# A change to a kernel

A Trainium2 kernel in Tile. Each change is traced through the code before it is run; then its result is given, and at the end why.

## The inputs

From the reference program:

~~~python
D_MODEL = 1024
BATCH = 1
SEQ = 1024
DEPTH = 2
GDN_HEADS = 4
GDN_DK = 128
GDN_DV = 128
GDN_CHUNK = 64
CONV_K = 4
MLA_HEADS = 8
MLA_Q_LORA = 384
MLA_KV_LORA = 256
MLA_NOPE = 128
MLA_ROPE = 64
MLA_DV = 128
ROPE_THETA = 10000.0
Q_BLOCK = 128
LRU_WIDTH = 512
LRU_BLOCKS = 8
LRU_BW = LRU_WIDTH // LRU_BLOCKS
RG_C = 8.0
RMS_EPS = 1e-6
L2_EPS = 1e-6
GDN_WIDTH = GDN_HEADS * GDN_DV
MLA_WIDTH = MLA_HEADS * MLA_DV
MIX_WIDTH = GDN_WIDTH + MLA_WIDTH + LRU_WIDTH
MLA_QK = MLA_NOPE + MLA_ROPE
IN_SPLITS = (GDN_HEADS * GDN_DK, GDN_HEADS * GDN_DK, GDN_WIDTH, GDN_HEADS, GDN_HEADS, GDN_WIDTH,
             MLA_Q_LORA, MLA_KV_LORA, MLA_ROPE, MLA_WIDTH,
             LRU_WIDTH, LRU_WIDTH)
IN_WIDTH = sum(IN_SPLITS)
kernel_name = "hybrid_gdn_mla_rglru_parallel_heads"
~~~

The reference program's inputs, by name, type and shape:

~~~text
x: float32 [1, 1024, 1024]
norm_gain: float32 [2, 1024]
w_in: float32 [2, 1024, 4808]
gdn_conv_w: float32 [2, 4, 1536]
gdn_a_log: float32 [2, 4]
gdn_dt_bias: float32 [2, 4]
gdn_out_norm: float32 [2, 128]
mla_q_norm: float32 [2, 384]
mla_w_uq: float32 [2, 384, 1536]
mla_kv_norm: float32 [2, 256]
mla_w_ukv: float32 [2, 256, 2048]
lru_conv_w: float32 [2, 4, 512]
lru_conv_b: float32 [2, 512]
lru_w_r: float32 [2, 8, 64, 64]
lru_b_r: float32 [2, 512]
lru_w_i: float32 [2, 8, 64, 64]
lru_b_i: float32 [2, 512]
lru_a_param: float32 [2, 512]
w_out: float32 [2, 2048, 1024]
final_norm: float32 [1024]
~~~

## The kernel

This version passes the check below. Parts that the changes do not touch are left out, as marked.

~~~python
import itertools
from contextlib import contextmanager
import numpy as np
import concourse.bass as bass
import concourse.tile as tile
from concourse import mybir
F32 = mybir.dt.float32
F32R = mybir.dt.float32r
AF = mybir.ActivationFunctionType
ALU = mybir.AluOpType
AX = mybir.AxisListType
T = 1024
DM = 1024
L = 2
H2 = 512
EPS = 1e-6
BIG = 1.0e30
C_NG = 0
C_GCONV = 8
C_LCONV = C_GCONV + 48
C_LCB = C_LCONV + 16
C_LBR = C_LCB + 4
C_LBI = C_LBR + 4
C_LAP = C_LBI + 4
C_QN = C_LAP + 4
C_KVN = C_QN + 3
C_ON = C_KVN + 2
C_ALOG = C_ON + 1
C_DTB = C_ALOG + 4
C_FN = C_DTB + 4
NPAR = C_FN + 8
K_ID = 0
K_U = 128
K_H0 = 256
K_H1 = 384
K_MA = 512
K_MT = 640
K_MZ = 768
K_CAUS = 896
K_ONE = 1024
NCON = 1152
MT_MISC = 0
MT_Q = 1
MT_K = 5
MT_V = 9
MT_GZ = 13
MT_MZ = 17
MT_LX = 25
MT_LZ = 29
MT_MQ = 33
MT_MKV = 36
NMT = 38
class Trunk:
    LOW = 20000
    PROJ = 0
    def __init__(self, tc, i, o):
        self.tc, self.nc, self.i, self.o = tc, tc.nc, i, o
    @contextmanager
    def prio(self, d):
        self.tc.cur_priority += d
        yield
        self.tc.cur_priority -= d
    def big(self):
        return self.pb.tile([128, T], F32, name="pbig", tag="pbig")
    def bank(self, tag):
        return self.ps.tile([128, H2], F32, name="ps" + tag, tag=tag)
    def act(self, out, in_, func, **kw):
        self.nc.scalar.activation(out, in_, func, **kw)
    def stt(self, out, in0, s, in1, op0, op1):
        self.nc.vector.scalar_tensor_tensor(out, in0, s, in1, op0, op1)
    def tt(self, out, a, b, op):
        self.nc.vector.tensor_tensor(out, a, b, op)
    def gts(self, out, a, s):
        self.nc.gpsimd.tensor_scalar(out, a, s, 1.0, ALU.mult, ALU.mult)
    def load_w(self, src, nk, cols):
        nc = self.nc
        n = nk * cols
        st = self.pw.tile([128, self.wn], F32, name="wst", tag="wst")
        nc.sync.dma_start(st[:, :n], src.rearrange("p k c -> p (k c)"))
        hi = self.pw.tile([128, self.wn], F32R, name="whi", tag="whi")
        lo = self.pw.tile([128, self.wn], F32R, name="wlo", tag="wlo")
        with self.prio(-self.LOW):
            if self.wn == 512:
                nc.scalar.copy(hi[:, :n], st[:, :n])
            else:
                nc.vector.tensor_copy(hi[:, :n], st[:, :n])
            nc.gpsimd.tensor_tensor(lo[:, :n], st[:, :n], hi[:, :n].bitcast(F32), ALU.subtract)
        return (hi[:, :n].rearrange("p (k c) -> p k c", k=nk),
                lo[:, :n].rearrange("p (k c) -> p k c", k=nk))
    def mm3(self, out, pairs):
        nc = self.nc
        n = len(pairs)
        for j, (ah, al, bh, bl) in enumerate(pairs):
            nc.tensor.matmul(out, ah, bh, start=(j == 0), stop=False)
            nc.tensor.matmul(out, ah, bl, start=False, stop=False)
            nc.tensor.matmul(out, al, bh, start=False, stop=(j == n - 1))
    def split(self, hi, lo, x, eng=None):
        self.nc.scalar.copy(hi, x)
        (eng or self.nc.vector).tensor_tensor(lo, x, hi.bitcast(F32), ALU.subtract)
    def in_tile(self, l, m):
        hi, lo = self.load_w(self.i["w_in"][l, m], 8, 128)
        p = self.big()
        with self.prio(self.LOW):
            for n in range(2):
                s = slice(n * H2, (n + 1) * H2)
                self.mm3(p[:, s], [(hi[:, k], lo[:, k], self.hh[k][:, s], self.hl[k][:, s]) for k in range(8)])
        return p
    def conv(self, y, p, w, bias=None):
        if bias is None:
            self.act(y, p, AF.Copy, scale=w[:, 3:4])
        else:
            self.act(y, p, AF.Identity, scale=w[:, 3:4], bias=bias)
        for d in (1, 2, 3):
            self.stt(y[:, d:], p[:, : T - d], w[:, 3 - d : 4 - d], y[:, d:], ALU.mult, ALU.add)
    def silu2(self, out, z):
        self.act(out, z, AF.Tanh, scale=0.5)
        self.stt(out, out, 1.0, z, ALU.add, ALU.mult)
    def c4(self, name):
        return self.pa.tile([128, T], F32, name=name, tag="c4", bufs=4)
    def newton(self, r, x):
        self.tt(x, x, r, ALU.mult)
        self.tt(x, x, r, ALU.mult)
        self.nc.vector.tensor_scalar(x, x, -0.5, 1.5, ALU.mult, ALU.add)
        self.tt(r, r, x, ALU.mult)
    def add_squares(self, alloc, acc, x, eng):
        sq = alloc("sq")
        self.act(sq, x, AF.Square)
        if acc is None:
            return sq
        eng.tensor_tensor(acc, acc, sq, ALU.add)
        return acc
    def rms_bcast(self, alloc, acc, n, ch, tag, fine=False):
        nc = self.nc
        r = alloc("rb")
# ... lines 135 to 145 left out
    def norm_half(self, alloc, xs, acc, n, gain, tag):
        r = self.rms_bcast(alloc, acc, H2, DM, tag)
        s = slice(n * H2, (n + 1) * H2)
        for k in range(8):
            h = alloc("hf")
            self.stt(h, xs[k], gain[:, k : k + 1], r, ALU.mult, ALU.mult)
            self.split(self.hh[k][:, s], self.hl[k][:, s], h)
    def new_h(self):
        self.hh = [self.ph.tile([128, T], F32R, name="h", tag="h") for _ in range(8)]
        self.hl = [self.ph.tile([128, T], F32R, name="h", tag="h") for _ in range(8)]
    def gates(self, l):
# ... lines 157 to 161 left out
        gt = pa.tile([128, 8, 64], F32, name="gt")
# ... lines 163 to 167 left out
        beta = pa.tile([128, 8, 4], F32, name="beta")
        self.act(beta, gt[:, :, 0:4], AF.Tanh, scale=0.5)
        nc.vector.tensor_scalar(beta, beta, 0.5, 0.5, ALU.mult, ALU.add)
        x1 = pa.tile([128, 8, 4], F32, name="x1")
        self.tt(x1, gt[:, :, 32:36], b3(par[:, C_DTB : C_DTB + 4]), ALU.add)
        na = pa.tile([128, 4], F32, name="na")
        self.act(na, par[:, C_ALOG : C_ALOG + 4], AF.Exp)
        sp = pa.tile([128, 8, 4], F32, name="sp")
        self.softplus(sp, x1, "gsp", [128, 8, 4])
        g = pa.tile([128, 8, 4], F32, name="g")
        self.stt(g, sp, -1.0, b3(na), ALU.mult, ALU.mult)
        gf = g.rearrange("p a b -> p (a b)")
        pc = self.bank("pr")
# ... lines 181 to 183 left out
        gs = pa.tile([128, 96], F32, name="gs")
        nc.vector.tensor_copy(gs, pc[:, :96])
        gc = gs[:, 0:32]
        ge = pa.tile([128, 96], F32, name="ge")
        self.act(ge, gs, AF.Exp)
        dec = pa.tile([128, 32], F32, name="dec")
# ... lines 190 to 194 left out
    def softplus(self, out, x, tag, shape):
        t = self.pg.tile(shape, F32, name="spt", tag=tag)
        self.act(t, x, AF.Abs)
        self.act(t, t, AF.Exp, scale=-1.0)
        self.act(t, t, AF.Ln, bias=1.0)
        self.stt(out, x, 0.0, t, ALU.max, ALU.add)
    def gdn_qkv(self, l, pr, kind, hd, P):
# ... lines 202 to 204 left out
        y = pa.tile([128, T], F32, name="kT", tag="kT", bufs=2) if kind == 1 else self.c4("y")
        c0 = C_GCONV + (kind * 4 + h) * 4
        with self.prio(-self.LOW):
# ... lines 208 to 214 left out
            wq = pa.tile([128, 8, 256], F32, name="wq", tag="wq", bufs=2)
# ... lines 216 to 225 left out
    def gdn_new(self):
        return {"kT": [], "vT": [], "wq": [], "ktok": [], "vtok": [], "attn": [], "u": {}, "kd": {},
                "sq": self.pa.tile([128, 8, 2], F32, name="sqk", tag="sqk", bufs=2)}
    def combos(self, q):
        return [(c, 2 * q + c // 2, c % 2, slice(c * 128, c * 128 + 128)) for c in range(4)]
    def gdn_tok(self, pr, P):
        nc, pa = self.nc, self.pa
        sk = pa.tile([128, 16], F32, name="sk", tag="sk", bufs=2)
        for q in range(4):
            for src, dst in (("kT", "ktok"), ("vT", "vtok")):
# ... lines 236 to 238 left out
                kt = pa.tile([128, H2], F32, name=dst, tag="kv2", bufs=8)
                nc.scalar.copy(kt, pk)
                P[dst].append(kt)
                if src == "kT":
                    j = pa.tile([128, 128], F32, name="junk", tag="junk", bufs=1)
                    for c, u, hd, cs in self.combos(q):
                        self.act(j, kt[:, cs], AF.Square, accum_out=sk[:, q * 4 + c : q * 4 + c + 1])
        sm = lambda n: pa.tile([128, 16], F32, name=n, tag=n, bufs=2)
# ... lines 247 to 260 left out
    def gdn_pre(self, pr, P, q):
        nc, pa, con = self.nc, self.pa, self.con
        ea = pa.tile([128, H2], F32, name="ea", tag="w1", bufs=1)
        et = pa.tile([128, H2], F32, name="et", tag="w2", bufs=1)
# ... lines 265 to 281 left out
        a = pa.tile([128, H2], F32, name="a", tag="am", bufs=2)
        for c, u, hd, cs in self.combos(q):
            self.stt(a[:, cs], pk[:, cs], P["nbr2"][:, q * 4 + c : q * 4 + c + 1], ea[:, cs], ALU.mult, ALU.mult)
        nc.sync.dma_start(self.dn[pr][:, q * H2 : (q + 1) * H2], a)
        pq = self.bank("pr")
        for c, u, hd, cs in self.combos(q):
            nc.tensor.matmul(pq[:, cs], P["kT"][hd][:, u * 128 : u * 128 + 128], P["wq"][hd][:, u, 64:192], start=True, stop=True)
        at = pa.tile([128, H2], F32, name="at", tag="attn", bufs=4)
        self.tt(at, pq, et, ALU.mult)
        P["attn"].append(at)
    def blocks(self, dram, b):
        return bass.AP(dram.tensor, dram.offset + b * (32 * 2048 + 32), [[128, 16], [2048, 32], [1, 32]])
    def gdn_inverse(self, pr):
        nc, pa = self.nc, self.pa
        nn = pa.tile([128, 32, 32], F32, name="inv", tag="inv", bufs=1)
        tmp = pa.tile([64, 256], F32, name="itmp", tag="itmp", bufs=1)
        n, nt = nn[0:64], nn[64:128]
        for b in range(4):
            nc.sync.dma_start(n[16 * b : 16 * b + 16], self.blocks(self.dn[pr], b))
        nc.vector.memset(n.rearrange("p i j -> p (i j)")[:, 0::33], 1.0)
        for k in range(1, 31):
# ... lines 303 to 308 left out
        for b in range(4):
            nc.sync.dma_start(self.blocks(self.dn[pr], b), n[16 * b : 16 * b + 16])
            nc.sync.dma_start(self.blocks(self.dz[pr], b), nt[16 * b : 16 * b + 16])
    def gdn_prep(self, pr, P, q):
        nc, pa, con = self.nc, self.pa, self.con
        qs = slice(q * H2, (q + 1) * H2)
        M = pa.tile([128, H2], F32, name="mt", tag="am", bufs=2)
        nc.sync.dma_start(M, self.dn[pr][:, qs])
        TT = pa.tile([128, H2], F32, name="tq", tag="tmat", bufs=1)
        nc.sync.dma_start(TT, self.dz[pr][:, qs])
        bv = pa.tile([128, H2], F32, name="bv", tag="bv", bufs=1)
        bk = pa.tile([128, H2], F32, name="bk", tag="bk", bufs=1)
        kd = pa.tile([128, H2], F32, name="kd", tag="kd", bufs=2)
        for c, u, hd, cs in self.combos(q):
# ... lines 323 to 326 left out
            self.gts(kd[:, cs], P["ktok"][q][:, cs], self.dec[:, gj : gj + 1])
        pz = self.bank("pr")
        for c, u, hd, cs in self.combos(q):
            nc.tensor.matmul(pz[:, cs], M[:, cs], TT[:, cs], start=True, stop=True)
        z = pa.tile([128, H2], F32, name="z", tag="w1", bufs=1)
        q4 = lambda ap: ap.rearrange("p (c j) -> p c j", c=4)
        self.tt(q4(z), q4(pz), con[:, K_MZ : K_MZ + 128].unsqueeze(1).to_broadcast([128, 4, 128]), ALU.mult)
        py = self.bank("pr")
        for c, u, hd, cs in self.combos(q):
            nc.tensor.matmul(py[:, cs], M[:, cs], z[:, cs], start=True, stop=True)
        tf = pa.tile([128, H2], F32, name="tf", tag="w2", bufs=1)
        self.tt(tf, py, TT, ALU.add)
        pw = self.bank("pr")
        for c, u, hd, cs in self.combos(q):
            nc.tensor.matmul(pw[:, cs], bk[:, cs], tf[:, cs], start=True, stop=True)
        for hd in range(2):
            base = P["wq"][hd][:, 2 * q : 2 * q + 2, 0:64]
            dst = bass.AP(base.tensor, base.offset, [list(base.ap[0]), list(base.ap[1]), [192, 2], [1, 64]])
            nc.scalar.copy(dst, pw.rearrange("p (u h c j) -> p u h c j", u=2, h=2, c=2)[:, :, hd])
        pu = self.bank("pr")
        for c, u, hd, cs in self.combos(q):
            nc.tensor.matmul(pu[:, cs], tf[:, cs], bv[:, cs], start=True, stop=True)
        uu = pa.tile([128, H2], F32, name="uu", tag="uu", bufs=2)
        nc.scalar.copy(uu, pu)
        P["u"][q], P["kd"][q] = uu, kd
    def gdn_scan(self, pr, P, q):
        nc, pa = self.nc, self.pa
        if q == 0:
            P["S"] = [pa.tile([128, 128], F32, name="S", tag="S", bufs=4) for _ in range(2)]
# ... lines 356 to 359 left out
        for ul in range(2):
            u = 2 * q + ul
            vn = pa.tile([128, 256], F32, name="vn", tag="vn", bufs=2)
            oq = pa.tile([128, 256], F32, name="qs", tag="qs", bufs=2)
            for par in range(2):
                r0 = 64 * par
                mine, other = slice(r0, r0 + 64), slice(64 - r0, 128 - r0)
                pS = self.bank("sc")
                pD = self.bank("sc")
                hs = [(hd, slice(hd * 128, hd * 128 + 128), u * 4 + 2 * pr + hd) for hd in range(2)]
                for hd, cs, gj in hs:
                    nc.tensor.matmul(pS[:, cs], P["wq"][hd][:, u, 128 * par : 128 * par + 128], S[hd], start=True, stop=True)
                self.tt(vn[mine, :], uu[mine, ul * 256 : ul * 256 + 256], pS[mine, :256], ALU.subtract)
                for hd, cs, gj in hs:
                    cq = slice((ul * 2 + hd) * 128, (ul * 2 + hd) * 128 + 128)
                    nc.tensor.matmul(pD[:, cs], kd[mine, cq], vn[mine, cs], start=True, stop=True)
                for hd, cs, gj in hs:
                    self.stt(S[hd], S[hd], self.egl[:, 32 * par + gj : 32 * par + gj + 1], pD[:, cs], ALU.mult, ALU.add)
                nc.scalar.copy(oq[mine, :], pS[other, 0:256])
            pO = self.bank("pr")
            for hd in range(2):
                cs = slice(hd * 128, hd * 128 + 128)
                cq = slice((ul * 2 + hd) * 128, (ul * 2 + hd) * 128 + 128)
                nc.tensor.matmul(pO[:, cs], P["attn"][q][:, cq], vn[:, cs], start=True, stop=True)
            for hd in range(2):
                cs = slice(hd * 128, hd * 128 + 128)
                cq = slice((ul * 2 + hd) * 128, (ul * 2 + hd) * 128 + 128)
                gj = u * 4 + 2 * pr + hd
                self.stt(o[:, cq], oq[:, cs], self.eg[:, gj : gj + 1], pO[:, cs], ALU.mult, ALU.add)
    def gdn_norm(self, pr, P):
        nc, pa = self.nc, self.pa
        jk = pa.tile([128, 128], F32, name="junk", tag="junk", bufs=1)
        ms = pa.tile([128, 16], F32, name="ms", tag="ms", bufs=2)
# ... lines 393 to 399 left out
        for q in range(4):
            o = P["attn"][q]
            for c, u, hd, cs in self.combos(q):
                self.gts(o[:, cs], o[:, cs], ms[:, 4 * q + c : 4 * q + c + 1])
            pt = self.bank("pr")
            for c, u, hd, cs in self.combos(q):
                j = hd * 256 + (c // 2) * 128
                nc.tensor.transpose(pt[:, j : j + 128], o[:, cs], self.ident)
            gz = pa.tile([128, H2], F32, name="gzh", tag="gzh", bufs=2)
            for hd in range(2):
# ... lines 410 to 413 left out
    def gate_split(self, p, scal, z, oh, ol):
        f = self.pf.tile([128, H2], F32, name="of", tag="of", bufs=2)
        self.stt(f, p, scal, z, ALU.mult, ALU.mult)
        self.split(oh, ol, f, self.nc.gpsimd)
    def gate_tile(self, l, m, dst):
        p = self.in_tile(l, m)
        z = self.c4("z")
        with self.prio(-self.LOW):
            self.silu2(z, p)
        self.nc.sync.dma_start(dst, z)
    def lru_params(self, l):
        nc, par = self.nc, self.par
        c8 = self.pg.tile([128, 4], F32, name="c8")
        n = self.pg.tile([128, 4], F32, name="nlap")
        nc.vector.tensor_scalar(n, par[:, C_LAP : C_LAP + 4], -1.0, None, ALU.mult)
        self.softplus(c8, n, "lsp", [128, 4])
        c8n = self.pg.tile([128, 4], F32, name="c8n")
        nc.vector.tensor_scalar(c8n, c8, -8.0, None, ALU.mult)
        nc.vector.tensor_scalar(c8, c8, 8.0, None, ALU.mult)
        self.c8, self.c8n = c8, c8n
    def lru(self, l):
        nc, pa, par = self.nc, self.pa, self.par
        st, res = [], []
        for m in range(4):
            p = self.in_tile(l, MT_LX + m)
            u = pa.tile([128, T], F32, name="u", tag="lu", bufs=4)
            with self.prio(-self.LOW):
                self.conv(u, p, par[:, C_LCONV + 4 * m : C_LCONV + 4 * m + 4], bias=par[:, C_LCB + m : C_LCB + m + 1])
            uh = pa.tile([128, T], F32R, name="uh", tag="uh", bufs=1)
            ul = pa.tile([128, T], F32R, name="ul", tag="ul", bufs=1)
            self.split(uh, ul, u, nc.gpsimd)
            hi, lo = self.load_w(self.i["w_lru"][l, m], 2, 128)
            gt = []
            for k in range(2):
                t = pa.tile([128, T], F32, name="lg", tag=("lr", "li")[k], bufs=4)
                cb = (C_LBR, C_LBI)[k] + m
                for n in range(2):
                    s = slice(n * H2, (n + 1) * H2)
                    pg = self.bank("sc")
                    self.mm3(pg, [(hi[:, k], lo[:, k], uh[:, s], ul[:, s])])
                    self.act(t[:, s], pg, AF.Sigmoid, bias=par[:, cb : cb + 1])
                gt.append(t)
            r, ii = gt
            self.tt(u, u, ii, ALU.mult)
            th = ii
            self.act(th, r, AF.Tanh, scale=self.c8[:, m : m + 1])
            st.append((u, r, th))
        for m in range(4):
            u, a, th = st[m]
            self.act(a, a, AF.Exp, scale=self.c8n[:, m : m + 1])
            a2 = pa.tile([128, T], F32, name="a2", tag="lt", bufs=2)
            self.act(a2, a, AF.Square)
            self.stt(th, a2, 1.0, th, ALU.add, ALU.mult)
        for m in range(4):
            u, a, th = st[m]
            self.act(th, th, AF.Sqrt)
            self.tt(u, u, th, ALU.mult)
            nc.vector.tensor_tensor_scan(th, a, u, 0.0, ALU.mult, ALU.add)
        for m in range(4):
            p = self.in_tile(l, MT_LZ + m)
            z = pa.tile([128, T], F32, name="lz", tag="lt", bufs=2)
            with self.prio(-self.LOW):
                self.silu2(z, p)
            oh = pa.tile([128, T], F32R, name="oh", tag="lo", bufs=8)
            ol = pa.tile([128, T], F32R, name="ol", tag="lo", bufs=8)
            for n in range(2):
                s = slice(n * H2, (n + 1) * H2)
                self.gate_split(st[m][2][:, s], 0.5, z[:, s], oh[:, s], ol[:, s])
            res.append((oh, ol))
        oa = []
        for h in range(4):
            f = pa.tile([128, T], F32, name="oaf", tag="li", bufs=4)
            nc.sync.dma_start(f, self.oad[h])
            oh = pa.tile([128, T], F32R, name="oah", tag="lu", bufs=4)
            ol = pa.tile([128, T], F32R, name="oal", tag="lr", bufs=4)
            self.split(oh, ol, f, nc.gpsimd)
            oa.append((oh, ol))
        return oa + res
    def lat_q(self, l):
        nc, par = self.nc, self.par
        acc = None
        for m in range(3):
            p = self.in_tile(l, MT_MQ + m)
            f = self.c4("mqf")
            with self.prio(-self.LOW):
                self.act(f, p, AF.Copy, scale=par[:, C_QN + m : C_QN + m + 1])
                nc.sync.dma_start(self.latd[m], f)
                acc = self.add_squares(self.c4, acc, p, nc.gpsimd)
            yield
        pq = self.bank("pr")
        for t in range(8):
            nc.tensor.matmul(pq[:, t : t + 1], acc[:, t * 128 : t * 128 + 128], self.con[:, K_ONE : K_ONE + 1], start=True, stop=True)
        ms = self.pg.tile([128, 8], F32, name="msq")
        sq = self.pg.tile([128, 8], F32, name="scq")
# ... lines 508 to 510 left out
        self.newton(sq, ms)
        nc.vector.tensor_scalar(sq, sq, 192.0 ** -0.5, None, ALU.mult)
        self.scq = sq
    def lat_kv(self, l):
        nc, par = self.nc, self.par
        raw, acc = [], None
        for m in range(2):
            p = self.in_tile(l, MT_MKV + m)
# ... lines 519 to 523 left out
            if m == 0:
                yield
        r = self.rms_bcast(self.c4, acc, T, 256, "pr", fine=True)
        for m in range(2):
            self.stt(raw[m], raw[m], par[:, C_KVN + m : C_KVN + m + 1], r, ALU.mult, ALU.mult)
            nc.sync.dma_start(self.latd[3 + m], raw[m])
        yield
    def split_latents(self):
        nc, lat = self.nc, self.ph
        self.mqs, self.mkvs = [], []
        for m in (3, 4, 0, 1, 2):
            f = lat.tile([128, T], F32, name="latf", tag="h")
            nc.sync.dma_start(f, self.latd[m])
            hi = lat.tile([128, T], F32R, name="lh", tag="h")
            lo = lat.tile([128, T], F32R, name="ll", tag="h")
            self.split(hi, lo, f, nc.gpsimd if m % 2 else None)
            (self.mqs if m < 3 else self.mkvs).append((hi, lo))
        cs = lat.tile([128, T], F32, name="cos", tag="h")
        sn = lat.tile([128, T], F32, name="sin", tag="h")
        nc.sync.dma_start(cs, self.i["rope"][0])
        nc.sync.dma_start(sn, self.i["rope"][1])
        self.cos, self.sin = cs, sn
        kx = lat.tile([128, T], F32, name="kx", tag="h")
        nc.sync.dma_start(kx[0:64], self.krd)
        kp = lat.tile([128, T], F32R, name="kp", tag="h")
        kl = lat.tile([128, T], F32R, name="kl", tag="h")
        for n in range(2):
            s = slice(n * H2, (n + 1) * H2)
            kr = self.rope(kx[0:64, s], 64, s)
            nc.scalar.copy(kp[0:64, s], kr)
            nc.scalar.copy(kp[64:128, s], kr)
            self.tt(kl[0:64, s], kr, kp[0:64, s].bitcast(F32), ALU.subtract)
        self.kp, self.kl = kp, kl
    SWAP = [j ^ 1 for j in range(32)]
    def rope(self, x, n, s):
        nc = self.nc
        w = self.ph.tile([128, 2, H2], F32, name="rw", tag="h")
        sw, rt = w[:n, 0], w[:n, 1]
        nc.vector.stream_shuffle(sw, x, self.SWAP)
        self.tt(rt, x, self.cos[:n, s], ALU.mult)
        nc.gpsimd.tensor_tensor(sw, sw, self.sin[:n, s], ALU.mult)
        nc.gpsimd.tensor_tensor(rt, rt, sw, ALU.add)
        return rt
    def halves(self, tag, bufs):
        return [self.pc.tile([128, H2], F32R, name=tag, tag=tag, bufs=bufs) for _ in range(2)]
    def attn_q_rope(self, l, pr, res):
        nc = self.nc
        hi, lo = self.load_w(self.i["w_uq"][l, 8 + pr], 3, 128)
        res.extend([self.halves("qr", 6), self.halves("qr", 6)])
        for n in range(2):
            s = slice(n * H2, (n + 1) * H2)
            p = self.bank("pj")
            with self.prio(self.PROJ):
                self.mm3(p, [(hi[:, k], lo[:, k], self.mqs[k][0][:, s], self.mqs[k][1][:, s]) for k in range(3)])
            y = self.rope(p, 128, s)
            for hd in range(2):
                src = y[64 * hd : 64 * hd + 64]
                q = res[hd][n]
                nc.scalar.copy(q[0:64], src)
                self.tt(q[64:128], src, q[0:64].bitcast(F32), ALU.subtract)
            yield
    def attn_proj(self, src, w, nk, tag, bufs, res):
        hi, lo = self.load_w(w, nk, 128)
        for n in range(2):
            s = slice(n * H2, (n + 1) * H2)
            h, lw = self.halves(tag, bufs)
            p = self.bank("pj")
            with self.prio(self.PROJ):
                self.mm3(p, [(hi[:, k], lo[:, k], src[k][0][:, s], src[k][1][:, s]) for k in range(nk)])
            with self.prio(-self.LOW):
                self.split(h, lw, p)
            res.append((h, lw))
            yield
    def attn_v(self, l, pr, V):
        hi, lo = self.load_w(self.i["w_uv"][l, pr], 2, 256)
        for b in range(4):
            p = self.bank("pj")
            for a in range(2):
                t = 2 * b + a
                ts = slice(t * 128, t * 128 + 128)
                with self.prio(self.PROJ):
                    self.mm3(p[:, a * 256 : a * 256 + 256],
                             [(self.mkvs[k][0][:, ts], self.mkvs[k][1][:, ts], hi[:, k], lo[:, k]) for k in range(2)])
            vh = self.pc.tile([128, H2], F32R, name="vh", tag="v", bufs=8)
            vl = self.pc.tile([128, H2], F32R, name="vl", tag="v", bufs=8)
            with self.prio(-self.LOW):
                self.split(vh, vl, p)
            V.append((vh, vl))
            yield
    def attn_scores(self, sb, q, qr, k, P):
        nc, pc, con = self.nc, self.pc, self.con
        qh, ql = q[sb]
        for qi in range(4):
            qb = sb * 4 + qi
            qs = slice(qi * 128, qi * 128 + 128)
            w = 128 * (qb + 1)
            pieces = [(0, w)] if w <= H2 else [(0, w // 2), (w // 2, w)]
            n = len(pieces)
            mx = pc.tile([128, 8], F32, name="mx", tag="mx", bufs=6)
            S = []
            for j, (k0, k1) in enumerate(pieces):
                ps = self.pb.tile([128, H2], F32, name="pS", tag="S")
                a = k0
                while a < k1:
                    e = min(k1, (a // H2 + 1) * H2)
                    kh, kl = k[a // H2]
                    ks = slice(a % H2, (e - 1) % H2 + 1)
                    out = ps[:, a - k0 : e - k0]
                    nc.tensor.matmul(out, qh[:, qs], kh[:, ks], start=True, stop=False)
                    nc.tensor.matmul(out, qh[:, qs], kl[:, ks], start=False, stop=False)
                    nc.tensor.matmul(out, ql[:, qs], kh[:, ks], start=False, stop=False)
                    nc.tensor.matmul(out, qr[sb][:, qs], self.kp[:, a:e], start=False, stop=False)
                    nc.tensor.matmul(out, qr[sb][0:64, qs], self.kl[0:64, a:e], start=False, stop=True)
                    a = e
                if j == n - 1:
                    dg = ps[:, k1 - k0 - 128 : k1 - k0]
                    self.tt(dg, dg, con[:, K_CAUS : K_CAUS + 128], ALU.add)
                S.append(ps[:, : k1 - k0])
                nc.vector.tensor_reduce(mx[:, j : j + 1], S[j], AX.X, ALU.max, negate=True)
            sc = self.scq[:, qb : qb + 1]
            if n == 2:
                self.stt(mx[:, 2:3], mx[:, 0:1], mx[:, 1:2], sc, ALU.min, ALU.mult)
            else:
                self.tt(mx[:, 2:3], mx[:, 0:1], sc, ALU.mult)
            pt = self.pp.tile([128, 512 * (sb + 1)], F32, name="P", tag=f"P{2 * (sb + 1)}", bufs=4)
            for j, (k0, k1) in enumerate(pieces):
                self.act(pt[:, k0:k1], S[j], AF.Exp, scale=sc, bias=mx[:, 2:3], accum_out=mx[:, 3 + j : 4 + j])
            if n == 2:
                self.tt(mx[:, 3:4], mx[:, 3:4], mx[:, 4:5], ALU.add)
            nc.vector.reciprocal(mx[:, 5:6], mx[:, 3:4])
            self.gts(pt[:, :w], pt[:, :w], mx[:, 5:6])
            P.append(pt)
            yield
    def attn_out(self, h, sb, P, V, oh, ol):
        nc, pc = self.nc, self.pc
        s = slice(sb * H2, (sb + 1) * H2)
        mz = pc.tile([128, H2], F32, name="mz", tag="mzh", bufs=1)
        nc.sync.dma_start(mz, self.mzd[h][:, s])
        po = self.bank("po")
        nkb = 4 * sb + 4
        for kb in range(nkb):
            q0 = max(0, kb - 4 * sb)
            tp = self.bank("tp")
            for qi in range(q0, 4):
                nc.tensor.transpose(tp[:, qi * 128 : qi * 128 + 128], P[qi][:, kb * 128 : kb * 128 + 128], self.ident)
            th = pc.tile([128, H2], F32R, name="pth", tag="pth", bufs=2)
            tl = pc.tile([128, H2], F32R, name="ptl", tag="ptl", bufs=2)
            w = slice(q0 * 128, H2)
            self.split(th[:, w], tl[:, w], tp[:, w])
            vh, vl = V[kb // 2]
            v0 = (kb % 2) * 256 + (h % 2) * 128
            vs = slice(v0, v0 + 128)
            nc.tensor.matmul(po[:, w], vh[:, vs], th[:, w], start=(kb == 0), stop=False)
            nc.tensor.matmul(po[:, w], vl[:, vs], th[:, w], start=False, stop=False)
            nc.tensor.matmul(po[:, w], vh[:, vs], tl[:, w], start=False, stop=(kb == nkb - 1))
            if kb < nkb - 1:
                yield
        self.gate_split(po, 0.5, mz, oh[:, s], ol[:, s])
    def out_tile(self, hi, lo, ops, n, tag, xt, xin, xout):
        nc = self.nc
        s = slice(n * H2, (n + 1) * H2)
        nc.sync.dma_start(xt, xin[:, s])
        p = self.bank(tag)
        with self.prio(self.OUTP):
            self.mm3(p, [(hi[:, k], lo[:, k], a[:, s], b[:, s]) for k, (a, b) in enumerate(ops)])
        with self.prio(-self.LOW):
            self.tt(xt, p, xt, ALU.add)
        if xout is not None:
            nc.sync.dma_start(xout[:, s], xt)
    def out_proj(self, wsrc, ops, xin, xout, tag):
        for m in range(8):
            hi, lo = self.load_w(wsrc[m], len(ops), 128)
            for n in range(2):
                xt = self.px.tile([128, H2], F32, name="xt", tag="xt")
                self.out_tile(hi, lo, ops, n, tag, xt, xin[m], xout[m])
                yield
    def out_proj_last(self, wsrc, ops, xin, xout, alloc):
        for n in range(2):
            xs, acc = [], None
            for m in range(8):
                hi, lo = self.load_w(wsrc[m], len(ops), 128)
                xt = self.pc.tile([128, H2], F32, name="xk", tag=("q", "qr")[n] if m < 6 else "k", bufs=6 if m < 6 else 8)
                self.out_tile(hi, lo, ops, n, "pj", xt, xin[m], xout and xout[m])
                with self.prio(-self.LOW):
                    acc = self.add_squares(alloc, acc, xt, (self.nc.gpsimd, self.nc.vector)[n])
                xs.append(xt)
            yield n, xs, acc
    def load_par(self, l):
        self.par = self.pg.tile([128, NPAR], F32, name="par", tag="par", bufs=2)
        self.nc.sync.dma_start(self.par, self.i["par"][l])
    def build(self):
        tc, nc, i = self.tc, self.nc, self.i
        PS = bass.MemoryType.PSUM
        DR = bass.MemoryType.DRAM
        sb = lambda name, bufs=1: tc.tile_pool(name=name, bufs=bufs, reuse_waits="tile")
        ps = lambda name, bufs: tc.tile_pool(name=name, bufs=bufs, space=PS, reuse_waits="tile")
        with sb("pk") as pk, sb("pg") as self.pg, sb("pf", 2) as self.pf, sb("ph", 16) as self.ph, \
                tc.tile_pool(name="pd", bufs=1, space=DR) as self.pd:
            self.con = pk.tile([128, NCON], F32, name="con")
            ep = pk.tile([128, 2], F32, name="ep")
# ... lines 724 to 726 left out
            dr = lambda name, p=128, n=T: self.pd.tile([p, n], F32, name=name)
# ... lines 728 to 735 left out
            with sb("p0") as p0, ps("ps0", 2) as self.ps:
                xs = []
                for n in range(2):
                    xs.append([p0.tile([128, H2], F32, name=f"x0_{n}_{k}") for k in range(8)])
                    for k in range(8):
                        nc.sync.dma_start(xs[n][k], i["x"][k][:, n * H2 : (n + 1) * H2])
                    if n == 0:
                        nc.sync.dma_start(self.con, i["con"])
                        self.ident = self.con[:, K_ID : K_ID + 128]
                        self.load_par(0)
                zz = p0.tile([128, H2], F32, name="zz")
# ... lines 747 to 750 left out
                al = lambda name: p0.tile([128, H2], F32, name=name, tag=name, bufs=6)
                for n in range(2):
                    acc = None
                    for k in range(8):
                        acc = self.add_squares(al, acc, xs[n][k], nc.vector)
                    self.norm_half(al, xs[n], acc, n, self.par[:, C_NG : C_NG + 8], "st")
            xin = [i["x"][k] for k in range(8)]
            for l in range(L):
                xd = [[dr(f"x_{l}_{g}_{m}") for m in range(8)] for g in range(5 if l < L - 1 else 4)]
                with sb(f"pw{l}", 2) as self.pw, ps(f"pb{l}", 2) as self.pb, ps(f"ps{l}", 2) as self.ps:
                    self.wn = 1024
                    with sb(f"pa{l}") as self.pa:
                        self.phase_a(l)
                    with sb(f"pl{l}") as self.pa, sb(f"px{l}", 3) as self.px:
                        for _ in self.out_proj(i["w_o1"][l], self.lru(l), xin, xd[0], "pr"):
                            pass
                with sb(f"pp{l}") as self.pp, sb(f"px{l}c", 2) as self.px, sb(f"pw{l}c", 2) as self.pw, \
                        sb(f"pc{l}") as self.pc, ps(f"pb{l}c", 3) as self.pb, ps(f"po{l}c", 1) as self.p1, \
                        ps(f"pj{l}c", 2) as self.pj, ps(f"pt{l}c", 2) as self.pt:
                    self.wn = 512
                    self.phase_c(l, xd)
                xin = xd[-1]
    def phase_a(self, l):
        self.OUTP = self.LOW
        self.onh = self.pg.tile([128, 1], F32, name="onh")
        self.nc.vector.tensor_scalar(self.onh, self.par[:, C_ON : C_ON + 1], 0.5, None, ALU.mult)
        self.gates(l)
        self.lru_params(l)
        def qkv(pr, P):
            for kind in (1, 2, 0):
                for hd in range(2):
                    self.gdn_qkv(l, pr, kind, hd, P)
                    yield
        def gate(ms, dst):
            for m, d in zip(ms, dst):
                self.gate_tile(l, m, d)
                yield
        P = [None, None]
        P[0] = self.gdn_new()
        for _ in qkv(0, P[0]):
            pass
        gz = [gate([MT_GZ + 2 * pr, MT_GZ + 2 * pr + 1], self.gzd[2 * pr : 2 * pr + 2]) for pr in range(2)]
        mz = gate([MT_MZ + h for h in range(8)], self.mzd)
        def fill0():
            yield from gz[0]
            yield from itertools.islice(mz, 8 - self.MZ1)
            P[1] = self.gdn_new()
            yield from qkv(1, P[1])
        def fill1():
            yield from self.lat_kv(l)
            yield from self.lat_q(l)
            yield from gz[1]
            yield from mz
        for pr, fill, n in ((0, fill0(), self.FILL[0]), (1, fill1(), self.FILL[1])):
            def go(k):
                for _ in range(k):
                    next(fill, None)
            Q = P[pr]
            self.gdn_tok(pr, Q)
            go(n[0])
            for q in range(4):
                self.gdn_pre(pr, Q, q)
                go(n[1])
            self.gdn_inverse(pr)
            go(n[2])
            self.gdn_prep(pr, Q, 0)
            go(n[3])
            for q in range(4):
                if q < 3:
                    self.gdn_prep(pr, Q, q + 1)
                self.gdn_scan(pr, Q, q)
                go(n[4])
            self.gdn_norm(pr, Q)
            go(99)
    MZ1 = 4
    FILL = ((1, 1, 2, 0, 1), (1, 0, 3, 0, 2))
    def phase_c(self, l, xd):
        nc, i = self.nc, self.i
        pools = {"tp": self.pt, "pj": self.pj, "po": self.p1}
        self.bank = lambda tag: pools[tag].tile([128, H2], F32, name="ps" + tag, tag=tag)
        self.OUTP = self.PROJ
        self.split_latents()
        al = lambda name: self.pc.tile([128, H2], F32, name=name, **{
            "sq": dict(tag="pth", bufs=2), "rb": dict(tag="mzh", bufs=1), "hf": dict(tag="v", bufs=8)}[name])
        q, k, qr, V, ops = ([[] for _ in range(9)] for _ in range(5))
        def proj_q(h):
            return self.attn_proj(self.mqs, i["w_uq"][l, h], 3, "q", 6, q[h])
        def proj_k(h):
            return self.attn_proj(self.mkvs, i["w_uk"][l, h], 2, "k", 8, k[h])
        def weave(*streams):
            at = sorted(((j + 0.5) / n, a) for a, (g, n) in enumerate(streams) for j in range(n))
            for _, a in at:
                next(streams[a][0], None)
            for g, n in streams:
                for _ in g:
                    pass
        def chain(*gens):
            for g in gens:
                yield from g
        for g in (proj_k(0), self.attn_q_rope(l, 0, qr[0]), proj_q(0)):
            for _ in g:
                pass
        pv, outp = iter(()), iter(())
        for h in range(8):
            pr = h // 2
            ops[h] = tuple(self.pc.tile([128, T], F32R, name="o", tag="ob", bufs=6) for _ in range(2))
            for sb in range(2):
                P = []
                sc = (self.attn_scores(sb, q[h], qr[pr][h % 2], k[h], P), 4)
                if h % 2 == 0 and sb == 0:
                    pj = (chain(self.attn_v(l, pr, V[pr]), proj_k(h + 1)), 6)
                elif h % 2 == 0:
                    if pr:
                        outp = self.out_proj(i["w_o2"][l, pr - 1], ops[h - 2 : h], xd[pr - 1], xd[pr], "pj")
                    pj = (chain(itertools.islice(outp, 8), proj_q(h + 1)), 10 if pr else 2)
                elif sb == 0:
                    pj = (outp, 8)
                elif h < 7:
                    pj = (chain(self.attn_q_rope(l, pr + 1, qr[pr + 1]), proj_q(h + 1), proj_k(h + 1)), 6)
                else:
                    pj = (iter(()), 0)
                weave(sc, (pv, 4 + 4 * (1 - sb)), pj)
                pv = self.attn_out(h, sb, P, V[pr], *ops[h])
        for _ in pv:
            pass
        if l < L - 1:
            self.load_par(l + 1)
            self.new_h()
            for n, xs, acc in self.out_proj_last(i["w_o2"][l, 3], ops[6:8], xd[3], xd[4], al):
                self.norm_half(al, xs, acc, n, self.par[:, C_NG : C_NG + 8], "po")
        else:
            for n, xs, acc in self.out_proj_last(i["w_o2"][l, 3], ops[6:8], xd[3], None, al):
                s = slice(n * H2, (n + 1) * H2)
                r = self.rms_bcast(al, acc, H2, DM, "po")
                for k in range(8):
                    f = al("hf")
                    self.stt(f, xs[k], self.par[:, C_FN + k : C_FN + k + 1], r, ALU.mult, ALU.mult)
                    nc.sync.dma_start(self.o["y"][k][:, s], f)
        del self.bank
def rope_order():
    p = np.empty(64, np.int64)
    p[0::2] = np.arange(32)
    p[1::2] = np.arange(32, 64)
    return p
def constants():
    con = np.zeros((128, NCON), np.float32)
    j, i = np.meshgrid(np.arange(128), np.arange(128), indexing="ij")
    same = (j // 64) == (i // 64)
# ... lines 899 to 907 left out
    inv = (1.0 / (np.float32(10000.0) ** (np.arange(0, 64, 2, dtype=np.float32) / np.float32(64)))).astype(np.float32)
    ang = (np.arange(T, dtype=np.float32)[None, :] * inv[:, None]).astype(np.float32)
    cos, sin = np.cos(ang), np.sin(ang)
    rope = np.zeros((2, 64, T), np.float32)
# ... lines 912 to 914 left out
def kblocks(w, nk, cols):
    a = w.reshape(w.shape[0], nk, 128, w.shape[2] // cols, cols)
    return np.ascontiguousarray(a.transpose(0, 3, 2, 1, 4))
def lay_out(inp):
# ... lines 919 to 927 left out
    par = np.zeros((L, 128, NPAR), np.float32)
    t = lambda v: v.reshape(L, -1, 128).transpose(0, 2, 1)
    par[:, :, C_NG : C_NG + 8] = t(f["norm_gain"])
    par[:, :, C_GCONV : C_GCONV + 48] = f["gdn_conv_w"].reshape(L, 4, 12, 128).transpose(0, 3, 2, 1).reshape(L, 128, 48)
# ... lines 932 to 938 left out
    par[:, :, C_ON : C_ON + 1] = t(f["gdn_out_norm"])
    par[:, :, C_ALOG : C_ALOG + 4] = f["gdn_a_log"][:, None, :]
    par[:, :, C_DTB : C_DTB + 4] = f["gdn_dt_bias"][:, None, :]
    par[:, :, C_FN : C_FN + 8] = f["final_norm"].reshape(8, 128).T[None]
    a["par"] = par
    g = np.zeros((L, 4, 128, 2, 128), np.float32)
    for k, wn in enumerate(("lru_w_r", "lru_w_i")):
        wb = f[wn].reshape(L, 4, 2, 64, 64)
        g[:, :, 0:64, k, 0:64] = wb[:, :, 0]
# ... lines 948 to 956 left out
    wo = f["w_out"]
    a["w_o1"] = kblocks(np.concatenate([wo[:, 0:512], wo[:, 1536:2048]], axis=1), 8, 128)
    a["w_o2"] = np.stack([kblocks(wo[:, 512 + 256 * p : 768 + 256 * p], 2, 128) for p in range(4)], axis=1)
    a["con"], a["rope"] = constants()
    return a
def kernel(**inputs):
    import concourse.bacc as bacc
    from concourse.bass_utils import run_bass_kernel_spmd
    arrays = {"in_" + k: v for k, v in lay_out(inputs).items()}
    nc = bacc.Bacc("TRN2", target_bir_lowering=False, num_devices=1)
    ins = {k[3:]: nc.dram_tensor(k, v.shape, mybir.dt.from_np(v.dtype), kind="ExternalInput").ap() for k, v in arrays.items()}
    out = nc.dram_tensor("out_y", (8, 128, T), F32, kind="ExternalOutput").ap()
    with tile.TileContext(nc) as tc:
        Trunk(tc, ins, {"y": out}).build()
    r = run_bass_kernel_spmd(nc, [arrays], core_ids=[0])
    y = np.asarray(r.results[0]["out_y"]).reshape(DM, T).T
    return np.ascontiguousarray(y).reshape(1, T, DM)
~~~

## The check

Each version is built for the chip and then run in the instruction-level simulator with its race detector on. The run must end, and the outputs must be finite and agree with the reference within bounds. A version can fail by a data race, a semaphore race, a deadlock, NaN or inf, wrong values, a read of memory that it has not written, or a refusal by the build. The simulator fills memory that was never written with NaN and refuses most reads of bytes that still belong to an earlier tile. Tile gives a tile its slot at its first write; tiles of one tag take their slots in the order in which the code first writes them, while other ready work may be reordered; a deadlock over slots is found when the kernel is built.

## Change 1, to the kernel above

~~~diff
--- before.py
+++ after.py
@@ -576,6 +576,7 @@
             with self.prio(self.PROJ):
                 self.mm3(p, [(hi[:, k], lo[:, k], self.mqs[k][0][:, s], self.mqs[k][1][:, s]) for k in range(3)])
             y = self.rope(p, 128, s)
+            yield
             for hd in range(2):
                 src = y[64 * hd : 64 * hd + 64]
                 q = res[hd][n]
@@ -610,9 +611,10 @@
                 self.split(vh, vl, p)
             V.append((vh, vl))
             yield
-    def attn_scores(self, sb, q, qr, k, P):
+    def attn_scores(self, h, sb, q, qr, k, P):
         nc, pc, con = self.nc, self.pc, self.con
         qh, ql = q[sb]
+        qr = qr[h % 2]
         for qi in range(4):
             qb = sb * 4 + qi
             qs = slice(qi * 128, qi * 128 + 128)
@@ -654,29 +656,38 @@
             self.gts(pt[:, :w], pt[:, :w], mx[:, 5:6])
             P.append(pt)
             yield
-    def attn_out(self, h, sb, P, V, oh, ol):
+    def attn_out(self, h, sb, P, V, ops):
         nc, pc = self.nc, self.pc
+        if sb == 0:
+            ops.extend(pc.tile([128, T], F32R, name="o", tag="ob", bufs=6) for _ in range(2))
+        oh, ol = ops
         s = slice(sb * H2, (sb + 1) * H2)
         mz = pc.tile([128, H2], F32, name="mz", tag="mzh", bufs=1)
         nc.sync.dma_start(mz, self.mzd[h][:, s])
         po = self.bank("po")
         nkb = 4 * sb + 4
-        for kb in range(nkb):
-            q0 = max(0, kb - 4 * sb)
-            tp = self.bank("tp")
-            for qi in range(q0, 4):
-                nc.tensor.transpose(tp[:, qi * 128 : qi * 128 + 128], P[qi][:, kb * 128 : kb * 128 + 128], self.ident)
-            th = pc.tile([128, H2], F32R, name="pth", tag="pth", bufs=2)
-            tl = pc.tile([128, H2], F32R, name="ptl", tag="ptl", bufs=2)
-            w = slice(q0 * 128, H2)
-            self.split(th[:, w], tl[:, w], tp[:, w])
-            vh, vl = V[kb // 2]
-            v0 = (kb % 2) * 256 + (h % 2) * 128
-            vs = slice(v0, v0 + 128)
-            nc.tensor.matmul(po[:, w], vh[:, vs], th[:, w], start=(kb == 0), stop=False)
-            nc.tensor.matmul(po[:, w], vl[:, vs], th[:, w], start=False, stop=False)
-            nc.tensor.matmul(po[:, w], vh[:, vs], tl[:, w], start=False, stop=(kb == nkb - 1))
-            if kb < nkb - 1:
+        prev = None
+        for kb in range(nkb + 1):
+            if kb < nkb:
+                q0 = max(0, kb - 4 * sb)
+                tp = self.bank("tp")
+                for qi in range(q0, 4):
+                    nc.tensor.transpose(tp[:, qi * 128 : qi * 128 + 128], P[qi][:, kb * 128 : kb * 128 + 128], self.ident)
+                th = pc.tile([128, H2], F32R, name="pth", tag="pth", bufs=2)
+                tl = pc.tile([128, H2], F32R, name="ptl", tag="ptl", bufs=2)
+                w = slice(q0 * 128, H2)
+                self.split(th[:, w], tl[:, w], tp[:, w])
+                here = (kb, w, th, tl)
+            if prev:
+                j, w, th, tl = prev
+                vh, vl = V[j // 2]
+                v0 = (j % 2) * 256 + (h % 2) * 128
+                vs = slice(v0, v0 + 128)
+                nc.tensor.matmul(po[:, w], vh[:, vs], th[:, w], start=(j == 0), stop=False)
+                nc.tensor.matmul(po[:, w], vl[:, vs], th[:, w], start=False, stop=False)
+                nc.tensor.matmul(po[:, w], vh[:, vs], tl[:, w], start=False, stop=(j == nkb - 1))
+            prev = here
+            if kb < nkb:
                 yield
         self.gate_split(po, 0.5, mz, oh[:, s], ol[:, s])
     def out_tile(self, hi, lo, ops, n, tag, xt, xin, xout):
@@ -690,12 +701,13 @@
             self.tt(xt, p, xt, ALU.add)
         if xout is not None:
             nc.sync.dma_start(xout[:, s], xt)
-    def out_proj(self, wsrc, ops, xin, xout, tag):
+    def out_proj(self, wsrc, ops, h0, xin, xout, tag):
         for m in range(8):
-            hi, lo = self.load_w(wsrc[m], len(ops), 128)
+            blocks = ops[h0 : h0 + 2] if h0 is not None else ops
+            hi, lo = self.load_w(wsrc[m], len(blocks), 128)
             for n in range(2):
                 xt = self.px.tile([128, H2], F32, name="xt", tag="xt")
-                self.out_tile(hi, lo, ops, n, tag, xt, xin[m], xout[m])
+                self.out_tile(hi, lo, blocks, n, tag, xt, xin[m], xout[m])
                 yield
     def out_proj_last(self, wsrc, ops, xin, xout, alloc):
         for n in range(2):
@@ -762,7 +774,7 @@
                     with sb(f"pa{l}") as self.pa:
                         self.phase_a(l)
                     with sb(f"pl{l}") as self.pa, sb(f"px{l}", 3) as self.px:
-                        for _ in self.out_proj(i["w_o1"][l], self.lru(l), xin, xd[0], "pr"):
+                        for _ in self.out_proj(i["w_o1"][l], self.lru(l), None, xin, xd[0], "pr"):
                             pass
                 with sb(f"pp{l}") as self.pp, sb(f"px{l}c", 2) as self.px, sb(f"pw{l}c", 2) as self.pw, \
                         sb(f"pc{l}") as self.pc, ps(f"pb{l}c", 3) as self.pb, ps(f"po{l}c", 1) as self.p1, \
@@ -824,6 +836,7 @@
             go(99)
     MZ1 = 4
     FILL = ((1, 1, 2, 0, 1), (1, 0, 3, 0, 2))
+    LAG = 0.3
     def phase_c(self, l, xd):
         nc, i = self.nc, self.i
         pools = {"tp": self.pt, "pj": self.pj, "po": self.p1}
@@ -832,47 +845,39 @@
         self.split_latents()
         al = lambda name: self.pc.tile([128, H2], F32, name=name, **{
             "sq": dict(tag="pth", bufs=2), "rb": dict(tag="mzh", bufs=1), "hf": dict(tag="v", bufs=8)}[name])
-        q, k, qr, V, ops = ([[] for _ in range(9)] for _ in range(5))
+        q, k, qr, V, ops = ([[] for _ in range(8)] for _ in range(5))
         def proj_q(h):
             return self.attn_proj(self.mqs, i["w_uq"][l, h], 3, "q", 6, q[h])
         def proj_k(h):
             return self.attn_proj(self.mkvs, i["w_uk"][l, h], 2, "k", 8, k[h])
-        def weave(*streams):
-            at = sorted(((j + 0.5) / n, a) for a, (g, n) in enumerate(streams) for j in range(n))
-            for _, a in at:
-                next(streams[a][0], None)
-            for g, n in streams:
-                for _ in g:
-                    pass
-        def chain(*gens):
-            for g in gens:
-                yield from g
+        todo = []
+        def spread(t0, t1, gen, n):
+            todo.extend((t0 + (t1 - t0) * (j + 0.5) / n, len(todo) + j, gen) for j in range(n))
+        D, E = self.LAG, 1.1
         for g in (proj_k(0), self.attn_q_rope(l, 0, qr[0]), proj_q(0)):
             for _ in g:
                 pass
-        pv, outp = iter(()), iter(())
         for h in range(8):
             pr = h // 2
-            ops[h] = tuple(self.pc.tile([128, T], F32R, name="o", tag="ob", bufs=6) for _ in range(2))
             for sb in range(2):
+                s, n = 2 * h + sb, 4 * sb + 5
                 P = []
-                sc = (self.attn_scores(sb, q[h], qr[pr][h % 2], k[h], P), 4)
-                if h % 2 == 0 and sb == 0:
-                    pj = (chain(self.attn_v(l, pr, V[pr]), proj_k(h + 1)), 6)
-                elif h % 2 == 0:
-                    if pr:
-                        outp = self.out_proj(i["w_o2"][l, pr - 1], ops[h - 2 : h], xd[pr - 1], xd[pr], "pj")
-                    pj = (chain(itertools.islice(outp, 8), proj_q(h + 1)), 10 if pr else 2)
-                elif sb == 0:
-                    pj = (outp, 8)
-                elif h < 7:
-                    pj = (chain(self.attn_q_rope(l, pr + 1, qr[pr + 1]), proj_q(h + 1), proj_k(h + 1)), 6)
-                else:
-                    pj = (iter(()), 0)
-                weave(sc, (pv, 4 + 4 * (1 - sb)), pj)
-                pv = self.attn_out(h, sb, P, V[pr], *ops[h])
-        for _ in pv:
-            pass
+                spread(s, s + 1, self.attn_scores(h, sb, q[h], qr[pr], k[h], P), 4)
+                spread(s + 1 + D, s + 1 + E, self.attn_out(h, sb, P, V[pr], ops[h]), n)
+        for pr in range(4):
+            t = 4 * pr
+            spread(t + D + (E - D) * 2 / 9, t + D + (E - D) * 10 / 9, self.attn_v(l, pr, V[pr]), 4)
+            spread(t + 0.05, t + D + (E - D) * 2 / 9, proj_k(2 * pr + 1), 2)
+            spread(t + E, t + 1.5, proj_q(2 * pr + 1), 2)
+            if pr < 3:
+                spread(t + 3 + D, t + 4, itertools.chain(self.attn_q_rope(l, pr + 1, qr[pr + 1]), proj_q(2 * pr + 2), proj_k(2 * pr + 2)), 8)
+                spread(t + 5.5, t + 7 + D, self.out_proj(i["w_o2"][l, pr], ops, 2 * pr, xd[pr], xd[pr + 1], "pj"), 16)
+        todo.sort(key=lambda e: e[:2])
+        for _, _, g in todo:
+            next(g, None)
+        for _, _, g in todo:
+            for _ in g:
+                pass
         if l < L - 1:
             self.load_par(l + 1)
             self.new_h()
~~~

### Trace

1. Hunks in order.
 - `attn_q_rope`: a `yield` between `self.rope(...)` and the copies into `qr` tiles; touches tag "h" (`rw`) and tag "qr".
 - `attn_scores`: takes `h`, picks `qr[h % 2]` inside the generator.
 - `attn_out`: creates the two "ob" tiles itself at `sb == 0`; matmuls of block j are written one trip after its transposes; touches "tp", "pth", "ptl", "po", "v", "mzh".
 - `out_proj`: new `h0`, slices `ops` late; the phase-A call passes `None`.
 - `phase_c`: `weave` is replaced by a sorted list `todo` of timed steps; touches the order of all tags in phase C and the `xd` indices.

2. `attn_q_rope`. Does `y` survive the new yield? `rope` takes `w` from `self.ph` tag "h", 16 slots. `split_latents` leaves 5 × 2 latents, `cos`, `sin`, `kp`, `kl` live: 14. The `f` tiles and `kx` have no later reader. Two slots remain. The n=0 `rw` is read at step 2, the n=1 `rw` is written at step 3. No release is needed later than its request. The steps are now 4 per call: rope 0, copies 0, rope 1, copies 1.

3. Step counts. The chain holds 4 + 2 + 2 = 8 yields, and `spread(..., 8)` matches. `attn_v` has 4, `proj_k`/`proj_q` 2, `out_proj` 16. `attn_out` yields nkb times and ends on another call: 5 for sb=0, 9 for sb=1, equal to `4 * sb + 5`; `next(g, None)` absorbs the end.

4. `attn_out` by hand, sb=0, nkb=4. kb=0: transposes, split into th0, `here=(0,...)`, `prev` is None, yield. kb=1: th1 written, then j=0 matmuls with `start=True` over the full w, since q0=0. kb=2: th2 needs the slot of th0 ("pth" bufs=2); its readers were written at kb=1. kb=4: no transposes; `prev` is (3, w of 384:512, th3), `stop=(3 == 3)`. Then `gate_split`. For sb=1 a middle trip kb=5 has q0=1 and then issues j=4 with its own stored w, 0:512. The overwritten `w, th, tl` are restored by the unpack, so no wrong width reaches a matmul. Each `tp` bank is read in the trip that fills it.

5. Times, with s=2h+sb, D=0.3, E=1.1. Scores: s+0.125 to s+0.875. `attn_out` sb=0: s+1.38, 1.54, 1.70, 1.86, 2.02; sb=1: s+1.344 to s+2.056 by 0.0889. With t=4pr: `proj_k(2pr+1)` t+0.157, t+0.371; `attn_v` t+0.567, 0.744, 0.922, 1.1; `proj_q(2pr+1)` t+1.2, 1.4; chain t+3.344 to t+3.956; `out_proj(pr)` t+5.556 to t+7.244. The key is `e[:2]`, so generators are never compared. Reading `len(todo)` while `extend` runs only affects tie-breaking.

6. Does any list get indexed too early? `scores(2pr+1, 0)` starts t+2.125, after q at t+1.4 and k at t+0.371. `scores(2pr+2, 0)` starts t+4.125, after t+3.956. `attn_out(2pr, 0)` reads V from t+1.54, after t+1.1. P is full at s+0.875, before s+1.344. `ops[h]` is extended at sb=0's first call; sb=1 unpacks two entries. Lists have length 8 and the largest index is 7.

7. "v" has 8 slots, and each `attn_v` needs all 8. Does the new pair overwrite V while head 2pr+1, sb=1 still multiplies? That stream runs at t+4.344 + 0.0889·i. Block b is last read at i=2b+2: t+4.522, 4.700, 4.878, 5.056. The new block b is written at t+4.567, 4.744, 4.922, 5.100. In ninths these are 2b+2.5 against 2b+3 of E−D, so each release stands before its request.

8. "po" (1 bank) and "mzh" (1): one `attn_out` ends at s+2.02 or s+2.056; the next starts at s+2.344 or s+2.38. They never overlap. P2/P4 (4 each): last transposes at s+1.86 or s+1.967, next use of the tag at s+2.125.

9. "ob", 6 slots, first written at the final call of sb=0: heads 0 to 7 at 2.02, 4.02, ..., 16.02. Head 3 (8.02) needs head 0, released by `out_proj(0)` ending at 7.244. Head 5 (12.02) needs head 2, ended at 11.244. Head 7 (16.02) needs head 4, ended at 15.244. The reader side: `out_proj(0)` starts at 5.556, and head 1's sb=1 finishes at 5.056; other pairs shift by 4. Both halves exist before any read.

10. "q", 6 slots: `proj_q(h+1)` n=0 takes slots left by q(h-1)[1]; n=1 needs q(h)[0], last read at t+0.875 against t+1.4, or t+2.875 against t+3.781. "k", 8 slots: the head two back is finished each time (t−0.125 against t+0.157; t+1.875 against t+3.869). "qr", 6 slots: new n=0 tiles at t+3.431, n=1 at t+3.606; the earliest-written old tiles, n=0 of both heads, are free by t+2.875.

11. Weight slots "wst/whi/wlo" have 2 each. Could three open generators form a cycle with the "pj" order? Intervals per pair: [0.157,0.371], [0.567,1.1], [1.2,1.4], [1.556,3.244] for the previous pair's `out_proj`, then 3.344–3.519, 3.694–3.781, 3.869–3.956. None intersect, so at most one weight tile is open across a yield, and no such cycle forms.

12. `out_proj`: `blocks = ops[h0:h0+2]` gives two `[oh, ol]` lists, and `for k, (a, b)` unpacks them. With `None` it uses all 8 tuples from `lru`, as `w_o1` needs. `w_o2[l, pr]` with `xd[pr] → xd[pr+1]` covers pr 0..2, and `out_proj_last` adds index 3 from `xd[3]`. The projection into `xd[pr+1]` ends at t+7.244, before its reader starts at t+9.556 (last: after the list). Nothing is added twice or skipped.

13. New operands: none has a new engine or memory. PSUM stays at 3+1+2+2=8 banks, which matches the Trainium skill's PSUM page. The `po` chain keeps one start and one stop in its own bank, with no second group opened there, the case that page warns about. Cross-engine waits come from the tile accesses, and no manual semaphore is touched. No SBUF tile grows.

14. Weighing: the tightest new access is `attn_v(pr+1)` writing "v" slots beside `attn_out(2pr+1, 1)`. It is closed by the half-ninth margin in `spread(t + D + (E - D) * 2 / 9, ...)`. No index, slot, weight-order or dataflow fault was found, so the forecast is a pass; the remaining risk is in scheduler behaviour over slots.

Verdict before the run: it passes the check (chance of passing: 93 in 100).

### Result

The version passed the check.

## Why change 1 passed

A near version deadlocked:

~~~text
DeadlockException: Deadlock detected!
Tile mz_5689 (needed by I-5690, InstDMACopy from kernel.py::666) is waiting for a slot of tag 'mzh' of pool 'pc0' (bufs=1); all of that tag's slots are held by mz_5575.
Tile xt_6489 (needed by I-6490, InstDMACopy from kernel.py::696) is waiting for a slot of tag 'xt' (without tag= or offset=, a tile's tag is its name) of pool 'px0c' (bufs=2); all of that tag's slots are held by xt_6419, xt_6430.
Tile whi_5392 (needed by I-5394, InstTensorCopy from kernel.py::84) is waiting for a slot of tag 'whi' (without tag= or offset=, a tile's tag is its name) of pool 'pw0c' (bufs=2); all of that tag's slots are held by whi_5355, whi_5372.
[cut]
~~~

From that version to this one:

~~~diff
--- before.py
+++ after.py
@@ -867,12 +867,10 @@
         for pr in range(4):
             t = 4 * pr
-            spread(t + D + (E - D) * 2 / 9, t + E, self.attn_v(l, pr, V[pr]), 4)
-            spread(t + 0.05, t + 1.5, proj_k(2 * pr + 1), 2)
-            spread(t + 0.05, t + 1.5, proj_q(2 * pr + 1), 2)
+            spread(t + D + (E - D) * 2 / 9, t + D + (E - D) * 10 / 9, self.attn_v(l, pr, V[pr]), 4)
+            spread(t + 0.05, t + D + (E - D) * 2 / 9, proj_k(2 * pr + 1), 2)
+            spread(t + E, t + 1.5, proj_q(2 * pr + 1), 2)
             if pr < 3:
-                spread(t + 3 + D, t + 3.7, self.attn_q_rope(l, pr + 1, qr[pr + 1]), 4)
-                spread(t + 3 + D, t + 3.9, proj_q(2 * pr + 2), 2)
-                spread(t + 3 + D, t + 3.9, proj_k(2 * pr + 2), 2)
-                spread(t + 4 + E, t + 7 + D, self.out_proj(i["w_o2"][l, pr], ops, 2 * pr, xd[pr], xd[pr + 1], "pj"), 16)
+                spread(t + 3 + D, t + 4, itertools.chain(self.attn_q_rope(l, pr + 1, qr[pr + 1]), proj_q(2 * pr + 2), proj_k(2 * pr + 2)), 8)
+                spread(t + 5.5, t + 7 + D, self.out_proj(i["w_o2"][l, pr], ops, 2 * pr, xd[pr], xd[pr + 1], "pj"), 16)
         todo.sort(key=lambda e: e[:2])
         for _, _, g in todo:
~~~

The schedule could most easily break on weights: `load_w` takes one tile each of `wst`, `whi` and `wlo`, with two slots per tag in phase C. The `whi` and `wlo` of a weight set stay held until the last matmul step that reads them.

In the near version, with t = 4·pr, `proj_k` and `proj_q` both step at t+0.4125 and t+1.1375, while `attn_v` starts at t+0.556. Two weight sets are therefore open when the third is requested. The second steps that would release them use "pj" banks behind `attn_v`'s first bank. One tag is first written in code order, so the slots never free.

The message fits: `whi_5392` waits while `whi_5355` and `whi_5372` hold the tag. The gaps of 17 and 20 suit a `proj_k` step (6 matmuls), then a `proj_q` step (9), then `attn_v`; that identification is likely, not named. The `mzh` and `xt` waits are likely downstream.

In the passing version `proj_k` ends at t+0.371, `attn_v` runs t+0.567 to t+1.1, and `proj_q` runs t+1.2 to t+1.4. `itertools.chain` puts the later three in series, and `out_proj` fits between at t+1.556 to t+3.244 (previous pair's). The deciding slot rule comes from the check's text and the message.

The near version also requested "v" blocks 2 and 3 early, at 0.867 and 1.022 against last reads at 0.878 and 1.056. Whether that alone deadlocks is not run.

On a chip. No chip run of this version is shown, and a pass in the simulator leaves that open.

The trace in hindsight. Step 11 decided it: it asked whether open generators could form a cycle through the weight slots and the "pj" order, and its disjoint intervals recount correctly. Step 7 closed the second risk, "v" reuse, with ninths 2b+2.5 against 2b+3. Step 14 called "v" the tightest access; its margin of half a ninth of 0.8, about 0.044, is indeed smaller than the least gap between weight intervals, 0.0875 (t+3.781 to t+3.869). No step leaned on left-out lines. The pass settles the doubt about scheduler behaviour over slots for this build; it does not show how much of the margins is needed.

To carry over. When generators sharing a small slot tag are interleaved by a time list, list for each the interval from its load to its last reading step. Check that no more are open at once than the tag has slots, especially where their releasing steps also queue in order on another shared tag.
